# A change to a kernel

A Trainium2 kernel in Tile. Each change is traced through the code before it is run; then its result is given, and at the end why.

## The inputs

From the reference program:

~~~python
D_MODEL = 1024
BATCH = 1
SEQ = 512
DEPTH = 2
N_A = DEPTH // 2
N_B = DEPTH - N_A
CONV_WIDTH = 31
N_HEADS = 8
HEAD_DIM = 64
V_DIM = 2 * HEAD_DIM
QK_WIDTH = 2 * N_HEADS * HEAD_DIM
V_WIDTH = N_HEADS * V_DIM
N_BUCKETS = 32
MAX_DISTANCE = 128
Q_BLOCK = 128
N_EXPERTS = 16
N_GROUPS = 4
EXPERTS_PER_GROUP = N_EXPERTS // N_GROUPS
TOP_K = 2
D_EXPERT = 512
ALPHA = (2.0 * DEPTH) ** 0.25
BETA = (8.0 * DEPTH) ** -0.25
LN_EPS = 1e-5
kernel_name = "yoco_conformer_diffattn_grouped_moe"
_drawn_inputs = setup_inputs
def setup_inputs(seed: int = 0) -> dict:
    key = jax.random.key(seed)
    ks = jax.random.split(key, 32)
    nrm = jax.random.normal
    D, f32 = D_MODEL, jnp.float32
    w_kv_k = nrm(ks[9], (D, QK_WIDTH), f32) * D ** -0.5
    w_kv_v = nrm(ks[10], (D, V_WIDTH), f32) * D ** -0.5 * BETA
    return {
        "x": nrm(ks[0], (BATCH, SEQ, D), f32),
        "a_w_pw1": nrm(ks[1], (N_A, D, 2 * D), f32) * D ** -0.5,
        "a_b_pw1": 0.02 * nrm(ks[2], (N_A, 2 * D), f32),
        "a_w_dw": nrm(ks[3], (N_A, CONV_WIDTH, D), f32) * CONV_WIDTH ** -0.5,
        "a_b_dw": 0.02 * nrm(ks[4], (N_A, D), f32),
        "a_ln_g": 1.0 + 0.02 * nrm(ks[5], (N_A, D), f32),
        "a_ln_b": 0.02 * nrm(ks[6], (N_A, D), f32),
        "a_w_pw2": nrm(ks[7], (N_A, D, D), f32) * D ** -0.5 * BETA,
        "a_b_pw2": 0.02 * nrm(ks[8], (N_A, D), f32),
        "w_kv": jnp.concatenate([w_kv_k, w_kv_v], axis=1),
        "b_w_q": nrm(ks[11], (N_B, D, QK_WIDTH), f32) * D ** -0.5,
        "b_lambda": 0.1 * nrm(ks[12], (N_B, 4, HEAD_DIM), f32),
        "b_subln_g": 1.0 + 0.02 * nrm(ks[13], (N_B, V_DIM), f32),
        "b_w_o": nrm(ks[14], (N_B, V_WIDTH, D), f32) * V_WIDTH ** -0.5 * BETA,
        "rel_bias": 0.5 * nrm(ks[15], (N_BUCKETS, N_HEADS), f32),
        "ln_mix_g": 1.0 + 0.02 * nrm(ks[16], (DEPTH, D), f32),
        "ln_mix_b": 0.02 * nrm(ks[17], (DEPTH, D), f32),
        "ln_ffn_g": 1.0 + 0.02 * nrm(ks[18], (DEPTH, D), f32),
        "ln_ffn_b": 0.02 * nrm(ks[19], (DEPTH, D), f32),
        "router_w": nrm(ks[20], (D, N_EXPERTS), f32) * D ** -0.5,
        "router_bias": 0.01 * nrm(ks[21], (N_EXPERTS,), f32),
        "moe_w_gate": nrm(ks[22], (DEPTH, N_EXPERTS, D, D_EXPERT), f32) * D ** -0.5,
        "moe_w_up": nrm(ks[23], (DEPTH, N_EXPERTS, D, D_EXPERT), f32) * D ** -0.5,
        "moe_w_down": nrm(ks[24], (DEPTH, N_EXPERTS, D_EXPERT, D), f32) * D_EXPERT ** -0.5 * BETA,
    }
def setup_inputs(seed=0):
    import zlib
    import numpy as np
    out = dict(_drawn_inputs(seed))
    spreads = {}
    factors = {'a_b_pw1': 3.638, 'b_subln_g': 4.482}
    for name, (base, spread) in spreads.items():
        noise = np.random.default_rng([zlib.crc32(name.encode()), seed]).standard_normal(out[name].shape)
        drawn = base * np.exp(spread * noise) if base else spread * noise
        out[name] = __import__('jax').numpy.asarray(drawn.astype(out[name].dtype))
    for name, factor in factors.items():
        out[name] = (out[name] * factor).astype(out[name].dtype)
    return out
~~~

## The kernel

This version passes the check below. Parts that the changes do not touch are left out, as marked.

~~~python
import itertools
import math
from contextlib import ExitStack
import numpy as np
import concourse.bass as bass
import concourse.tile as tile
from concourse import mybir
from concourse._compat import with_exitstack
F32 = mybir.dt.float32
F32R = mybir.dt.float32r
F16 = mybir.dt.float16
I32 = mybir.dt.int32
# ... lines 13 to 15 left out
AX = mybir.AxisListType
PSUM = bass.MemoryType.PSUM
DRAM = bass.MemoryType.DRAM
P = 128
D = 1024
T = 512
NT = T // P
KC = D // P
TAPS = 31
HEADS = 8
E = 16
NG = 4
F = 512
EPS = 1e-5
ALPHA = 4.0 ** 0.25
# ... lines 31 to 37 stand in the diff
SEG_ORDER = (1, 4, 3, 0, 7, 5, 2, 6)
CV_BANKS = (4, 5, 6)
PE_BANKS = (0, 1, 2, 3)
STAT_BANKS = (2, 3, 7)
W1_LOW = 'VVGVGVVGVVVVVVVV'
HL_LOW = 'G'
W2_SLOT = (2, 3, 0, 1)
W2_LOW = 'VGGVGVGV'
LN_LOW = 'VVGGVVGG'
# ... lines 47 to 60 stand in the diff
    p = np.arange(P)
    c[:, C_ID:C_ID + P] = np.eye(P)
    c[:, C_TRI:C_TRI + P] = (p[:, None] < p[None, :])
    c[:, C_IOTA:C_IOTA + P] = p[None, :] + 1
    c[:, C_TID:C_TID + NT] = p[:, None] + P * np.arange(NT)[None, :]
    q = np.arange(4)
# ... lines 67 to 72 stand in the diff
    large = 16 + (np.log(nf / 16) / math.log(8.0) * 16).astype(np.int32)
    bucket = np.where(n < 16, n, np.minimum(large, 31))
    oh = np.zeros((33, L_REL), np.float32)
# ... lines 76 to 86 left out
    def add(self, eng, cost, fn, reads=(), writes=(), prio=0):
        i = len(self.todo)
        after = set()
# ... lines 90 to 126 left out
        self.tiles = tiles
# ... lines 128 to 139 left out
        self.buf, self.at = buf, 0
    def tile(self, shape):
        n = math.prod(shape[1:])
        v = self.buf[0:shape[0], self.at:self.at + n]
        self.at += n
        return v.rearrange("p (a b) -> p a b", b=shape[2]) if len(shape) == 3 else v
@with_exitstack
def trunk(ctx: ExitStack, tc, x, a_w_pw1, a_b_pw1, a_w_dw, a_b_dw, a_ln_g, a_ln_b, a_w_pw2, a_b_pw2,
# ... lines 148 to 151 left out
    V, A, G, S, PE = nc.vector, nc.scalar, nc.gpsimd, nc.sync, nc.tensor
    uid = [0]
    def nm(s):
        uid[0] += 1
        return f"{s}_{uid[0]}"
    cp = ctx.enter_context(tc.tile_pool(name="cp", bufs=1))
    ring = ctx.enter_context(tc.tile_pool(name="ring", bufs=1, reuse_waits="tile"))
# ... lines 159 to 167 left out
    dr = ctx.enter_context(tc.tile_pool(name="dr", bufs=1, space=DRAM))
    def pbank(tag, shape):
        p, n = psum[tag]
        return p.tile(shape, F32, tag=tag, name=nm(tag), bufs=n)
    def bank(shape):
        return pbank("mm", shape)
    def tbank(shape):
        return pbank("tp", shape)
    psum_plan(all=8)
    nxt, under_way = {}, []
# ... lines 178 to 183 left out
        return pool.tile(shape, F32, tag=tag, name=nm("raw"), bufs=n)
    def load(src, shape, raw=None):
        raw = place(shape) if raw is None else raw
        to = [(raw[:, i], part) for i, part in enumerate(src)] if isinstance(src, (list, tuple)) else [(raw, src)]
# ... lines 188 to 195 left out
    def parts(raw, first=V):
# ... lines 197 to 199 left out
        hi, lo = (ring.tile(list(src.shape), F32R, tag=t, name=nm(t), bufs=4) for t in ("hi", "lo"))
        split(hi, lo, src, low)
        return hi, lo
    def slots(pool):
# ... lines 204 to 209 left out
    def split(hi, lo, src, low=V):
# ... lines 211 to 213 left out
        PE.matmul(acc, sh, mh, start=first, stop=False)
        PE.matmul(acc, sh, ml, start=False, stop=False)
        return PE.matmul(acc, sl, mh, start=False, stop=last).ins
    xs = [dr.tile([T, D], F32, name=f"xs{i}") for i in range(2)]
# ... lines 218 to 220 left out
    ident = cp.tile([P, P], F32, name="ident")
    A.dma_start(ident, cst[:, C_ID:C_ID + P])
    cs = cp.tile([P, C_W - C_TID], F32, name="cs")
    G.dma_start(cs, cst[:, C_TID:C_W])
# ... lines 225 to 231 stand in the diff
    V.memset(ones, 1.0)
    zero = cp.tile([P, 1], F32, name="zero")
    V.memset(zero, 0.0)
    ones16 = cp.tile([P, P], F16, name="ones16")
# ... lines 236 to 238 left out
    with tc.tile_pool(name="wide0", bufs=1, reuse_waits="tile", side="right") as ip:
# ... lines 240 to 244 left out
    V.tensor_scalar(tidp, tid, 1.0, None, op0=ALU.add)
# ... lines 246 to 248 left out
    def piece_in(w, h):
        return w.rearrange("(h p j) f -> h p j f", h=2, j=4)[h]
    def transpose_tokens(dsts, src):
        for h in range(2):
            v, pt = channels(src, h), tbank([P, 4, P])
# ... lines 254 to 257 left out
    def negated_logits(l, dst, pl, mv, rs):
        _, gains, shifts = rterms[l]
        V.scalar_tensor_tensor(dst, gains, mv[:, 0:1], pl, op0=ALU.mult, op1=ALU.subtract)
        V.scalar_tensor_tensor(dst, dst, rs[:, 0:1], shifts, op0=ALU.mult, op1=ALU.subtract)
    def t4(name, shape, dt=F32):
        return cp.tile(shape, dt, tag=name, name=nm(name))
    def load_sigmoid(after):
# ... lines 265 to 273 stand in the diff
        def dve(cost, fn, reads=()):
            plan.add("DVE", cost, fn, reads, [rk])
        def ranks(rank, key, n):
            full = [P, n, 4, 4]
            before = R["before"][:, 0:n]
            plan.add("DVE", .06 + n / 60, lambda: V.tensor_tensor(
                before, key[:, :, None, :].to_broadcast(full), key[:, :, :, None].to_broadcast(full),
                op=ALU.subtract), [], [rk, "before"])
            plan.add("DVE", .06 + n / 60, lambda: V.tensor_tensor(
                before, before, tie4[:, None].to_broadcast(full), op=ALU.is_gt), [], [rk, "before"])
            plan.add("DVE", .06 + n / 60, lambda: V.tensor_reduce(rank, before, axis=AX.X, op=ALU.add),
                     ["before"], [rk])
# ... lines 286 to 296 left out
        done, pc = R["done"], R["pc"][:, :, 0:E]
# ... lines 298 to 304 left out
        dve(.08, lambda: V.scalar_tensor_tensor(pos[:, b], pc[:, b], 1.0, msk[:, b], op0=ALU.add, op1=ALU.mult),
            [("pc", b)])
        if last:
            def total():
# ... lines 309 to 315 stand in the diff
        V.tensor_scalar(pad, ips, 0.0, 4096.0, op0=ALU.is_equal, op1=ALU.mult)
        V.scalar_tensor_tensor(ix, ips, -1.0, pad, op0=ALU.add, op1=ALU.add)
    def select_tasks(plan, b, R, z, zk, banks, late):
        k = R.setdefault("picked", 0)
        R["picked"] += 1
        plan.add("DVE", .2, lambda: V.tensor_tensor(
            late["oh0"][:, b], iota1, R["pos"][:, b, 0:1].to_broadcast([P, P]), op=ALU.is_equal),
            [("route", b), "late"], [("oh", b), ("aT", 0)])
# ... lines 324 to 332 left out
        plan.add("DVE", .2, lambda: V.tensor_tensor(
            late["oh1"][:, b], iota1, R["pos"][:, b, 1:2].to_broadcast([P, P]), op=ALU.is_equal),
            [("route", b), "late"], [("oh1", b), ("aT", 1), "rel"])
        if k == NT - 1:
            ips = R["pc"][:, NT, E:E + 1]
# ... lines 338 to 340 left out
            plan.add("PE", .2, find, [("oh1", c) for c in range(NT)], [("pc", "ips")], 0)
            R["ix1"] = t4("ix1", [P, 1], I32)
            plan.add("DVE", .2, lambda: rows_of(R["ix1"], t4("pad1", [P, 1]), ips), [("pc", "ips")], ["ix1"])
            for h in range(2):
# ... lines 345 to 357 stand in the diff
        for k in (1, 2):
            V.tensor_tensor(g, g, gp[:, :, :, k - 1], op=ALU.subtract)
# ... lines 360 to 418 stand in the diff
            V.scalar_tensor_tensor(y[1][:, n], accs[n], R["last"][:, NT:NT + 1], y[0][:, n].bitcast(F32), op0=ALU.mult,
                                   op1=ALU.subtract)
            if not n:
                for b in range(NT):
                    V.tensor_scalar(to[:, b], iota1, R["last"][:, b:b + 1], None, op0=ALU.is_equal)
    def last_added(plan, b, src, dst, dk, banks, y, to, on_pe=False):
# ... lines 425 to 433 left out
                plan.add("DVE", .6, lambda c=c, bank_=bank_: V.tensor_tensor(dst[:, c], src[:, c], bank_, op=ALU.add),
                         [bkey], dk[n], 0)
    def norm_tasks(plan, b, r, hks, how, gains, gkeys, then=None, summed=None):
        add = plan.add
# ... lines 438 to 452 left out
            add("DVE", .07, lambda: V.scalar_tensor_tensor(nr, mv[:, 0:1], -1.0, rs, op0=ALU.mult, op1=ALU.mult),
                [mk, rk], [("nr", b)])
        for n, rv in enumerate(halves):
            c = slice(512 * n, 512 * (n + 1))
            if how[n] == "F":
                add("DVE", .66, lambda rv=rv, c=c, n=n: V.scalar_tensor_tensor(
                    rv, src[n], mv[:, 0:1], gains[0][:, c], op0=ALU.subtract, op1=ALU.mult),
                    [mk, *gkeys[:1], *sks[n]], hks[n])
                add("DVE", .66, lambda rv=rv, c=c: V.scalar_tensor_tensor(
                    rv, rv, rs, gains[1][:, c], op0=ALU.mult, op1=ALU.add), [rk, *gkeys[1:]], hks[n])
            else:
                add("ACT", .71, lambda rv=rv, n=n: A.activation(rv, src[n], AF.Identity, scale=rs[:, 0:1],
                                                                bias=nr[:, 0:1]), [rk, ("nr", b), *sks[n]], hks[n])
                for k, (e, op) in enumerate(zip(how[n], (ALU.mult, ALU.add))):
                    name, eng, cost = dict(V=("DVE", V, .6), G=("POOL", G, 1.2))[e]
                    add(name, cost, lambda rv=rv, c=c, k=k, eng=eng, op=op: eng.tensor_tensor(
                        rv, rv, gains[k][:, c], op=op), gkeys[k:k + 1], hks[n], NORM_PRIO)
            if then:
# ... lines 471 to 477 stand in the diff
            ways.append([*order[2:4], order[-1], *order[4:], *order[:2]])
            st.callback(ways.pop)
            xg_bufs = {}
            def onehot(pcol, n=1):
                oh = mp.tile([P, NT, P], F16, tag="oh", name=nm("oh"), bufs=3)
                full = [P, NT, n, P // n]
                nxt["hot"] = V.tensor_tensor(oh.rearrange("p b (n s) -> p b n s", n=n),
                                             iota1[:, None, None, 0:P // n].to_broadcast(full),
                                             pcol[:, :, :, None].to_broadcast(full), op=ALU.is_equal).ins
                return oh
            def slot_rows(ips, n, tag="ix", bufs=8):
                pad = mp.tile([P, 4], F32, tag="pad", name=nm("pad"))
# ... lines 490 to 501 stand in the diff
                t = mp.tile([P, 4], F32, tag="sgt", name=nm("sgt"))
                V.tensor_scalar(t[:, :n], gps[:, :, 2], 2.0 ** -24, None, op0=ALU.mult)
                V.scalar_tensor_tensor(t[:, :n], gps[:, :, 1], 2.0 ** -12, t[:, :n], op0=ALU.mult, op1=ALU.add)
                V.tensor_tensor(sg[:, :n], t[:, :n], gps[:, :, 0], op=ALU.add)
                return sg
            def gather(ixcol, i):
                if i % 2 not in xg_bufs:
                    xg_bufs[i % 2] = mp.tile([P, D], F32, name=f"xg{i}_{l}", bufs=1)
                    G.memset(xg_bufs[i % 2], 0.0)
                xg = xg_bufs[i % 2]
                G.indirect_dma_start(out=xg, out_offset=None, in_=xsrc[:, :],
                                     in_offset=bass.IndirectOffsetOnAxis(ap=ixcol, axis=0),
                                     bounds_check=T - 1, oob_is_err=False)
                return xg
            def half_view(t):
                return t[:, :].rearrange("t (h c) -> (t h) c", h=2)
            def gather_halves(ixcol, i):
                xg = xg_bufs[i % 2]
                G.indirect_dma_start(out=xg[:, 0:512], out_offset=None, in_=half_view(xsrc),
                                     in_offset=bass.IndirectOffsetOnAxis(ap=ixcol, axis=0),
                                     bounds_check=2 * T - 1, oob_is_err=False)
                return xg
            def new_xt():
                return [mp.tile([P, KC, P], F32R, tag=t, name=nm(t)) for t in ("xgh", "xgl")]
            def transposed(xg, to=None):
                xh, xl = to or new_xt()
                transpose_tokens(lambda h, pt: split(xh[:, 4 * h:4 * h + 4], xl[:, 4 * h:4 * h + 4], pt), xg)
                return xh, xl
# ... lines 530 to 536 left out
            def halves_out(w, third=V):
                raws = w if isinstance(w, list) else loads_out(w)
                return [parts(r.rearrange("p a b -> p (a b)").rearrange("p (j d) -> p j d", j=2), third if h else V)
                        for h, r in enumerate(raws)]
# ... lines 541 to 550 left out
            def gated(w, xT, between=None, sg=None):
                g = project(*xT, halves_in(w), between)
                if sg is None:
                    sg = mp.tile([P, F], F32, tag="sg", name=nm("sg"), bufs=1)
                A.activation(sg, g, AF.Silu)
                return sg
            def product(w, xT, sg):
                u = project(*xT, halves_in(w))
                V.tensor_tensor(sg, sg, u, op=ALU.mult)
                return sg
            def turned(hh):
                hT = mp.tile([P, 4, P], F32R, tag="hTh", name=nm("hTh"), bufs=1)
                hL = mp.tile([P, 4, P], F32R, tag="hTl", name=nm("hTl"), bufs=1)
                hv = hh.rearrange("t (p j) -> t j p", j=4)
                pt = tbank([P, 4, P])
                for j in range(4):
                    PE.transpose(pt[:, j], hv[:, j], ident)
                split(hT, hL, pt)
                return hT, hL
            def new_y():
                return mp.tile([P, D], F32, tag="y", name=nm("y"), bufs=Y_BUFS)
            def expert_out(wd, hT, hL, ixcol, gcol, y=None, third=V):
                wdp = halves_out(wd, third)
                y = new_y() if y is None else y
                accs = product_out(wdp, hT, hL)
                for n in range(2):
                    A.activation(y[:, n * 512:(n + 1) * 512], accs[n], AF.Copy, scale=gcol)
                G.indirect_dma_start(out=ydst[:, :], out_offset=bass.IndirectOffsetOnAxis(ap=ixcol, axis=0),
                                     in_=y, in_offset=None, bounds_check=T - 1, oob_is_err=False,
                                     compute_op=ALU.add)
            def product_out(wdp, hT, hL):
                accs = [bank([P, 512]) for _ in range(2)]
                for h in range(2):
                    for j in range(2):
                        wh, wl = wdp[h][j]
                        k = 2 * h + j
                        for n in range(2):
                            c = slice(n * 512, (n + 1) * 512)
                            mm3(accs[n], hT[:, k], hL[:, k], wh[:, 0, c], wl[:, 0, c], k == 0, k == 3)
                return accs
            rows, gate = {}, {}
            def find_rows(es, ohs):
                ips = tbank([P, len(es)])
                for k, e in enumerate(es):
                    if e not in ohs:
                        ohs[e] = onehot(R["pos"][:, :, e:e + 1])
                    for b in range(NT):
                        PE.matmul(ips[:, k:k + 1], ohs[e][:, b], tidp[:, b:b + 1], start=(b == 0), stop=(b == NT - 1))
                t = slot_rows(ips, len(es))
                for k, e in enumerate(es):
                    rows[e] = t[:, k:k + 1]
            def find(es, ohs):
                fps = tbank([P, len(es), 4])
                for k, e in enumerate(es):
# ... lines 605 to 613 stand in the diff
                        for b in range(NT):
                            V.tensor_scalar(R["last"][:, b:b + 1], fps[:, k, 3:4], -float(P * b), None, op0=ALU.add)
                    gate[e] = t[:, k:k + 1]
                    rows.setdefault(e, ix[:, k:k + 1])
            xT, ohs = {}, {}
            def extra_block(j):
                def t(name, shape, dt=F32):
                    return mp.tile(shape, dt, tag=name, name=nm(name), bufs=1)
                nb = R["nb"]
                pre3 = mp.tile([P, NT, P], F16, tag="oh", name=nm("pre3"), bufs=3)
# ... lines 624 to 627 left out
                pre = t("pre", [P, E])
# ... lines 629 to 631 left out
                s1 = t("ovs1", [P, E])
                V.tensor_scalar(s1, pre, float(j), None, op0=ALU.is_le)
                hot = t("ovhot", [P, E])
                V.scalar_tensor_tensor(hot, pin, float(j), s1, op0=ALU.is_gt, op1=ALU.mult)
                ev = t("ovev", [P, 1])
                V.tensor_tensor(s1, hot, R["pi"], op=ALU.mult)
                V.tensor_reduce(ev, s1, axis=AX.X, op=ALU.add)
# ... lines 639 to 645 stand in the diff
                off = t("ovoff", [P, 1])
                V.tensor_reduce(off, s1, axis=AX.X, op=ALU.add)
                hot_b = hot[:, None, :].to_broadcast([P, NT, E])
                w3 = t("ovw3", [P, NT, E])
                pj = t("ovpj", [P, NT, 1])
                V.tensor_tensor(w3, R["pos"], hot_b, op=ALU.mult)
# ... lines 652 to 656 left out
                    V.tensor_tensor(w3, R["gp"][:, :, :, k], hot_b, op=ALU.mult)
                    V.tensor_reduce(gj32[:, :, k:k + 1], w3, axis=AX.X, op=ALU.add)
                V.tensor_copy(gj, gj32)
                oh = onehot(pj, 2)
                ips = tbank([P, 1])
                gps = tbank([P, 1, 3])
                for b in range(NT):
# ... lines 664 to 708 stand in the diff
                    blk = extra_block(j)
                    for k, w in enumerate(weights_of(blk["er"])):
                        v = w.rearrange("(p j) d -> p j d", j=4)
                        for i, raw in enumerate(kept[k]):
                            A.dma_start(raw, v[:, 2 * i:2 * (i + 1)] if k == 2 else piece_in(w, i))
# ... lines 714 to 780 stand in the diff
                        run_block(dict(ix=rows["mid"], sg=gate["mid"], xg=ahd["mid"]), kept)
                        run_extra(0)
                    under_way.clear()
            return accs
    def split_tasks(plan, hi, lo, src, n, hk, lk, sk, low="V", prio=0, lprio=None, after=None):
# ... lines 786 to 794 left out
    def rows_out(plan, l, b, z, zk, acc, turned, logit, rx, norm, last=False):
        add = plan.add
        zs = [slice(512 * n, 512 * (n + 1)) for n in range(2)]
        for n in range(2):
            add("DVE", .6, lambda n=n: V.scalar_tensor_tensor(
                z[:, zs[n]], z[:, zs[n]], ALPHA, acc[n][0], op0=ALU.mult, op1=ALU.add), [acc[n][1]], [(zk, n)])
        for n in range(2):
            pt, pk = turned[n]
# ... lines 803 to 828 left out
                add("DVE", .07, lambda: V.scalar_tensor_tensor(
                    norm["nr"], norm["mv", b][:, 0:1], -1.0, norm["rs", b], op0=ALU.mult, op1=ALU.mult), [nk], ["nr"])
# ... lines 831 to 838 left out
                add("DVE", .66, lambda zv=zv, n=n, k=k, at=at, op=op: V.scalar_tensor_tensor(
                    zv(), zv(), at()[:, 0:1], norm[k][:, zs[n]], op0=op, op1=ALU.mult if k == "g" else ALU.add),
                    [nk, "ln_" + k], [(zk, n)], 1)
        for to, prio in ((xs[l], 0), (ys[l], 2)):
# ... lines 843 to 856 left out
                        pieces[i].append([ring.tile([P, 2, 512], F32R, tag=t, name=nm(t), bufs=4) for t in ("hi", "lo")])
# ... lines 858 to 873 left out
    ma = ma_stack.enter_context(tc.tile_pool(name="m0a", bufs=1, reuse_waits="tile"))
# ... lines 875 to 879 left out
    hh = [ma.tile([P, T + TAPS - 1], F32R, name=nm("hh")) for _ in range(2)]
    hl = [ma.tile([P, T + TAPS - 1], F32R, name=nm("hl")) for _ in range(2)]
    prod = [ma.tile([P, T], F32, name=nm("prod")) for _ in range(3)]
# ... lines 883 to 900 left out
    plan = Plan()
    add = plan.add
# ... lines 903 to 959 left out
        add("DVE", .1, lambda: V.tensor_copy(vt, bk[7][:, 0:41]), [("bk", 7)], ["vt"], 1)
# ... lines 961 to 967 left out
            add("DVE", .2, lambda u=u, pt=pt: V.tensor_copy(wT[:, 4 * u:4 * u + 4, 0:TAPS], pt[:, :, 0:TAPS]),
                [("bk", 7)], [("wT", u)], 1)
# ... lines 970 to 1028 left out
            add("DVE", .67, lambda c=c, na=na: V.scalar_tensor_tensor(
                h[:, c, TAPS - 1:], bk[na], vt[:, c:c + 1], sig, op0=ALU.add, op1=ALU.mult),
                [("bk", na), "sig"], [("h", c)])
# ... lines 1032 to 1038 left out
                add("DVE", .1, lambda: V.tensor_copy(gc, bk[7][:, 320:352]), [("bk", 7)] + slab_in, ["gc"], 2)
# ... lines 1040 to 1049 left out
                add("DVE", .1, lambda: V.tensor_copy(sums, pw), [("bk", 7)], ["sums"], 9)
# ... lines 1051 to 1073 left out
        at, w = None, 0
# ... lines 1075 to 1116 left out
                        add("DVE", .72, lambda v=v, dst=dst: V.tensor_scalar(
                            dst, h[:, c, v:v + T], wT[:, c, v:v + 1], bias, op0=ALU.mult, op1=ALU.add),
                            hk + wk + ["vt"], [dk], prio)
                    else:
                        src = y[c] if at[0] == "y" else bk[at[1]]
                        add("DVE", .663, lambda v=v, dst=dst, src=src: V.scalar_tensor_tensor(
                            dst, h[:, c, v:v + T], wT[:, c, v:v + 1], src, op0=ALU.mult, op1=ALU.add),
                            hk + wk + [at], [dk], prio)
# ... lines 1125 to 1177 left out
    def change():
        ma_stack.close()
        mb = mb_stack.enter_context(tc.tile_pool(name="m0b", bufs=1, reuse_waits="tile"))
        more0[0] = (sm0.enter_context(raw_pool("right")), "a", 2)
        late.update(g=mb.tile([P, D], F32, name="g0"), b=mb.tile([P, D], F32, name="b0"))
        late.update({("rx", i): mb.tile([P, KC, P], F32, name=nm("rxT")) for i in range(2)})
        late["oh0"] = mb.tile([P, NT, P], F32, name=nm("oh0"))
        late["rel"] = mb.tile([33, HEADS], F32, name="rel")
        late["rh"] = mb.tile([P, 2, L_REL], F32, name="rh")
        late["oh1"] = late["rh"][:, 0, 0:256].bitcast(F16).rearrange("p (a b) -> p a b", b=P)
# ... lines 1188 to 1288 left out
    cb = cst_.enter_context(tc.tile_pool(name="cmb0", bufs=1, reuse_waits="tile"))
# ... lines 1290 to 1364 left out
    def change():
# ... lines 1366 to 1369 left out
        at = ats.enter_context(tc.tile_pool(name="m1a", bufs=1, reuse_waits="tile"))
# ... lines 1371 to 1640 left out
~~~

## The check

Each version is built for the chip and then run in the instruction-level simulator with its race detector on. The run must end, and the outputs must be finite and agree with the reference within bounds. A version can fail by a data race, a semaphore race, a deadlock, NaN or inf, wrong values, a read of memory that it has not written, or a refusal by the build. The simulator fills memory that was never written with NaN and refuses most reads of bytes that still belong to an earlier tile. Tile gives a tile its slot at its first write; tiles of one tag take their slots in the order in which the code first writes them, while other ready work may be reordered; a deadlock over slots is found when the kernel is built. The race detector takes semaphore waits and drains, with what follows from them, as order. Queue order serves between TensorE's matmuls and transposes, except in the row-tile case below; on another engine it does not order a compute instruction's write after an earlier compute instruction's read, whatever the distance. It also counts as data races, when nothing orders them, two engines on one PSUM bank and 32-partition quadrant, reads included; two matmuls from different row tiles of one tiling mode into one bank and quadrant; and two Pool instructions in which different Q7 cores both read or both write the same 16 partitions, the cores being counted from each operand's start partition. A wait on an engine's compute instruction covers its earlier compute instructions. Most reads of SBUF or PSUM bytes last written under another tensor's name are refused, padding included.

## Change 1, to the kernel above

~~~diff
--- before.py
+++ after.py
@@ -31,7 +31,7 @@
 LAM0 = 0.8 - 0.6 * math.exp(-0.3 * 1)
 BIG = 1.0e30
 MAX_EXTRA = 12
-FIRST = ((0, 0), (1, 0), (0, 1), (2, 0), (1, 1), (0, 2), (2, 1), (1, 2), (0, 3))
+FIRST = ((0, 0), (1, 0), (0, 1), (2, 0), (1, 1), (0, 2), (2, 1), (1, 2), (2, 2))
 RAW = 4
 W_LOW = "VV" * 16
 SEGS = {0: 'G31', 1: 'V31', 2: 'G31', 3: 'V31', 4: 'P31', 5: 'V31', 6: 'P24 V7', 7: 'V31'}
@@ -47,14 +47,19 @@
 PRI = {'x': 3, 'w1': 0, 'diag': 2, 'prod': 0, 'add': 4, 'turn': 3, 'w2': 6, 'bp2': 8, 'gw': 3, 'conv': 5, 'tiny': 2, 'hh': 1}
 LN_PARTS = ((3, 6, 2), (0, 4), (7, 1, 5))
 FIRST_NORM = ("F", "F", "F", "GG", "VV", "GV", "F", "GG")
-MID = 12
+STATIC = 3
+SMALL = range(8, 14)
+MID = 14
+BY_RANK = (14, 3, 4, 5, 6, 7, 15, 8, 9, 10, 11, 12, 13)
+CAP = [64 if i in SMALL else P for i in range(E)]
 NORM_PRIO = 1
 Y_BUFS = 1
 IN_FLIGHT = 3
 LAST = ("GG", "GG", "F", "F", "GG", "VV", "F", "F")
 C_ID, C_TRI, C_IOTA, C_TID, C_TIE, C_EXP = 0, 128, 256, 384, 388, 404
 C_HALF = 420
-C_W = 421
+C_KROW, C_CAP, C_THR, C_KCOL, C_ECOL, C_ORD = 421, 437, 453, 460, 461, 462
+C_W = 494
 L_REL = 384
 def shape_constants():
     c = np.zeros((P, C_W), np.float32)
@@ -67,6 +72,17 @@
     c[:, C_TIE:C_TIE + 16] = np.where(q[None, :] < q[:, None], -2.0 ** -126, 0.0).reshape(1, -1)
     c[:, C_EXP:C_EXP + E] = np.arange(E)[None, :]
     c[:, C_HALF] = (p >= 64) - 2.0
+    e = np.arange(E)
+    c[:, C_KROW:C_KROW + E] = np.where(e < STATIC, -1e5, -e)
+    c[:, C_CAP:C_CAP + E] = CAP
+    c[:, C_THR:C_THR + 7] = 64 * np.arange(7)
+    c[:, C_KCOL] = np.where(p % E < STATIC, 1e6, -(p % E))
+    c[:, C_ECOL] = p % E
+    for q in range(2 * E):
+        for i in range(E):
+            v = (0 if i == q % E else 99) if q % E < STATIC else 99 if i < STATIC else BY_RANK.index(i)
+            c[q, C_ORD + E * (q // E) + i] = v
+            c[q, C_ORD + E * (1 - q // E) + i] = 99
     rel = 255 - np.arange(L_REL)
     n = np.maximum(rel, 0)
     nf = np.maximum(n, 1).astype(np.float32)
@@ -225,7 +241,8 @@
     tid = cs[:, 0:NT]
     tie4 = cs[:, C_TIE - C_TID:C_TIE - C_TID + 16].rearrange("p (a b) -> p a b", a=4)
     eidx = cs[:, C_EXP - C_TID:C_EXP - C_TID + E]
-    halfm2 = cs[:, C_HALF - C_TID:C_HALF - C_TID + 1]
+    halfm2, krow, caps, thr, kcol, ecol, ordt = (cs[:, a - C_TID:a - C_TID + n] for a, n in (
+        (C_HALF, 1), (C_KROW, E), (C_CAP, E), (C_THR, 7), (C_KCOL, 1), (C_ECOL, 1), (C_ORD, 2 * E)))
     mhalf = cp.tile([P, 8], F32, name="mhalf")
     V.memset(mhalf, -0.5)
     ones = cp.tile([P, P], F32, name="ones")
@@ -265,9 +282,11 @@
         A.activation(cp.tile([P, 1], F32, tag="sgl", name=nm("sgl")), after, AF.Sigmoid)
     def route_tasks(plan, b, R, room):
         if not R:
-            R.update({k: t4(k, [P, NT, E]) for k in ("aff", "sel", "o1", "pos")}, msk=t4("msk", [P, NT, E], F16),
+            pg = t4("pg", [P, NT, 2, E])
+            R.update({k: t4(k, [P, NT, E]) for k in ("aff", "sel", "o1")}, msk=t4("msk", [P, NT, E], F16),
+                     pg=pg, pos=pg[:, :, 0],
                      rank=t4("rank", [P, NT, NG, 4]), gs=t4("gs", [P, NT, NG]), gr=t4("grank", [P, NT, NG]),
-                     before=t4("before", [P, NG, 4, 4]), cnt=t4("cnt", [P, E]), pc=room)
+                     before=t4("before", [P, NG, 4, 4]), cnt=t4("cnt", [P, 2, E]), pc=room)
         aff, sel, o1, pos, msk, rank, gs, gr = (R[k] for k in ("aff", "sel", "o1", "pos", "msk", "rank", "gs", "gr"))
         g4 = lambda t: t[:, b].rearrange("p (g e) -> p g e", g=NG)
         rk = ("route", b)
@@ -309,7 +328,7 @@
                 for c in range(NT):
                     PE.matmul(pc[:, NT], ones16, msk[:, c], start=(c == 0), stop=(c == NT - 1))
             plan.add("PE", .2, total, [("route", c) for c in done], [("pc", NT)], 1)
-            plan.add("DVE", .07, lambda: V.tensor_copy(R["cnt"], pc[:, NT]), [("pc", NT)], ["cnt"], 2)
+            plan.add("DVE", .07, lambda: V.tensor_copy(R["cnt"], pc[:, NT, None, :].to_broadcast([P, 2, E])), [("pc", NT)], ["cnt"], 2)
             plan.add("ACT", 1.3, lambda: A.activation(cp.tile([P, 1], F32, tag="sgl", name=nm("sgl")), aff[:, b, 0:1],
                                                       AF.Silu), [rk], ["table"], 3)
     def rows_of(ix, pad, ips):
@@ -345,13 +364,43 @@
                 ks = slice(4 * h, 4 * h + 4)
                 split_tasks(plan, *(Later(lambda i=i, ks=ks: R["xT0"][:, i, ks]) for i in range(2)), banks[h][0], 512,
                             ("xT0", 0, h), ("xT0", 1, h), [banks[h][1], "xT0"])
-    def route_gates(R):
-        g, m1 = R["o1"], t4("gm1", [P, NT, 1])
+    def arrange(R, bank, room, pool):
+        def t(name, shape, dt=F32):
+            return pool.tile(shape, dt, tag=name, name=nm(name), bufs=1)
+        g, m1, pg, n = R["o1"], t4("gm1", [P, NT, 1]), R["pg"], 2 * E
         V.tensor_tensor(g, R["aff"], R["msk"], op=ALU.mult)
         V.tensor_reduce(m1, g, axis=AX.X, op=ALU.add)
         V.reciprocal(m1, m1)
         V.tensor_scalar(m1, m1, 1.0 / ALPHA, None, op0=ALU.mult)
-        V.tensor_tensor(g, g, m1.to_broadcast([P, NT, E]), op=ALU.mult)
+        V.tensor_tensor(pg[:, :, 1], g, m1.to_broadcast([P, NT, E]), op=ALU.mult)
+        pb, pt = bank([P, 512]), bank([P, NT, P])
+        PE.matmul(pb[0:n, 160:161], R["cnt"].rearrange("p a e -> p (a e)"), ident[:, 0:1], start=True, stop=True)
+        for b in range(NT):
+            PE.transpose(pt[0:n, b], pg[:, b].rearrange("p a e -> p (a e)"), ident)
+        pgT = room[0:n, 0:512].rearrange("p (b t) -> p b t", b=NT)
+        A.activation(pgT, pt[0:n], AF.Copy)
+        kr, hot = (R[k].rearrange("p a b c -> p (a b c)")[0:n, 0:m] for k, m in (("before", E), ("rank", n)))
+        kc, rank = t("kc", [n, 2]), t("krk", [n, 1])
+        V.scalar_tensor_tensor(kr, R["cnt"][0:n, 0], 16.0, krow[0:n], op0=ALU.mult, op1=ALU.add)
+        V.tensor_copy(kc[:, 1:2], pb[0:n, 160:161])
+        V.scalar_tensor_tensor(kc[:, 0:1], kc[:, 1:2], 16.0, kcol[0:n], op0=ALU.mult, op1=ALU.add)
+        V.tensor_scalar(kr, kr, kc[:, 0:1], None, op0=ALU.is_gt)
+        V.tensor_reduce(rank, kr, axis=AX.X, op=ALU.add)
+        V.tensor_scalar(hot, ordt[0:n], rank[:, 0:1], None, op0=ALU.is_equal)
+        PE.matmul(pb[:, 128:144], ecol[0:E].to_broadcast([E, P]), hot[0:E, 0:E], start=True, stop=True)
+        for b in range(NT):
+            PE.matmul(pb[:, n * b:n * (b + 1)], pgT[:, b], hot, start=True, stop=True)
+        PE.matmul(pb[:, 144:160], kc[0:E, 1:2].to_broadcast([E, P]), hot[0:E, 0:E], start=True, stop=True)
+        pii, pi = t4("pii", [P, E], I32), t4("pi", [P, E])
+        V.tensor_copy(pii, pb[:, 128:144])
+        slots, gates = R["sel"], R["aff"]
+        for k, to in enumerate((slots, gates)):
+            A.activation(to, pb[:, 0:n * NT].rearrange("p (b a e) -> p b a e", a=2, e=E)[:, :, k], AF.Copy)
+        V.tensor_copy(pi, pb[:, 128:144])
+        R.update(pos=slots, gates=gates, pi=pi, pii=pii, over=t("ovr", [P, E]))
+        V.tensor_tensor(R["over"], pb[:, 144:160], caps, op=ALU.subtract)
+    def gate_parts(R):
+        g = R["gates"]
         gp = t4("gp", [P, NT, E, 4], F16)
         V.tensor_copy(gp[:, :, :, 3], tidp[:, :, None].to_broadcast([P, NT, E]))
         V.tensor_copy(gp[:, :, :, 0], g)
@@ -360,59 +409,22 @@
             V.tensor_scalar(g, g, 4096.0, None, op0=ALU.mult)
             V.tensor_copy(gp[:, :, :, k], g)
         R["gp"] = gp
-        cnt = R["cnt"]
-        nb = t4("nb", [P, E])
-        nb2 = t4("nb2", [P, E])
-        V.tensor_scalar(nb, cnt, float(P), None, op0=ALU.is_gt)
-        for k in range(1, 6):
-            V.tensor_scalar(nb2, cnt, float(P + 64 * k), None, op0=ALU.is_gt)
-            V.tensor_tensor(nb, nb, nb2, op=ALU.add)
-        R["nb"] = nb
-    def bring_forward(R, pool):
+    def beyond_first(R, pool):
         def t(name, shape, dt=F32):
             return pool.tile(shape, dt, tag=name, name=nm(name), bufs=1)
-        nb, n = R["nb"], E - MID
-        over, sc, hot, h1, stay, pi = (t(k, [P, E]) for k in ("bfo", "bfs", "bfh", "bf1", "bfn", "bfp"))
-        mx, has, at = t("bfx", [P, 1]), t("bfa", [P, 1]), slice(MID, MID + 1)
-        V.tensor_scalar(sc, eidx, MID - .5, None, op0=ALU.is_gt)
-        V.scalar_tensor_tensor(over, nb, 0.0, sc, op0=ALU.is_gt, op1=ALU.mult)
-        V.tensor_scalar(sc, eidx, -1.0, float(E), op0=ALU.mult, op1=ALU.add)
-        V.tensor_tensor(sc, sc, over, op=ALU.mult)
-        V.tensor_reduce(mx, sc, axis=AX.X, op=ALU.max)
-        V.scalar_tensor_tensor(hot, sc, mx[:, 0:1], over, op0=ALU.is_equal, op1=ALU.mult)
-        V.tensor_scalar(has, mx, 0.0, None, op0=ALU.is_gt)
-        V.tensor_copy(h1, hot)
-        V.scalar_tensor_tensor(h1[:, at], hot[:, at], 1.0, has, op0=ALU.add, op1=ALU.subtract)
-        V.tensor_scalar(stay, hot, -1.0, 1.0, op0=ALU.mult, op1=ALU.add)
-        def change(a, k, tag):
-            rest = list(a.shape[3:])
-            full = [P, k, n] + rest
-            m = lambda v: (v[:, None, MID:E, None] if rest else v[:, None, MID:E]).to_broadcast(full)
-            old, new = t(tag + "o", [P, k, 1] + rest, a.dtype), t(tag + "n", [P, k, 1] + rest)
-            prod = pool.tile([P, NT, P], F16, tag="oh", name=nm("prod"), bufs=3).rearrange("p a b -> p (a b)")
-            prod = prod.bitcast(F32)[:, 0:math.prod(full[1:])]
-            prod = prod.rearrange("p (b e k) -> p b e k", b=k, e=n) if rest else prod.rearrange("p (b e) -> p b e", b=k)
-            G.tensor_copy(old, a[:, :, at])
-            G.tensor_tensor(prod, a[:, :, MID:E], m(h1), op=ALU.mult)
-            if rest:
-                V.tensor_reduce(new[:, :, 0], prod.rearrange("p b e k -> p b k e"), axis=AX.X, op=ALU.add)
-            else:
-                V.tensor_reduce(new, prod, axis=AX.X, op=ALU.add)
-            G.tensor_tensor(prod, old.to_broadcast(full), m(hot), op=ALU.mult)
-            G.tensor_tensor(a[:, :, MID:E], a[:, :, MID:E], m(stay), op=ALU.mult)
-            G.tensor_tensor(a[:, :, MID:E], a[:, :, MID:E], prod, op=ALU.add)
-            G.tensor_copy(a[:, :, at], new)
-        V.tensor_copy(pi, eidx)
-        for a, k, tag in ((pi[:, None], 1, "bfi"), (nb[:, None], 1, "bfb"), (R["pos"], NT, "bfq"), (R["gp"], NT, "bfg")):
-            change(a, k, tag)
-        V.tensor_tensor(nb[:, at], nb[:, at], has, op=ALU.subtract)
-        nx, nxi, pii = t("bfr", [P, 2]), t4("nxi", [P, 2], I32), t4("pii", [P, E], I32)
+        over, nb, has, nx, nxi = R["over"], t("nb", [P, E]), t("has", [P, 1]), t("nx", [P, 2]), t4("nxi", [P, 2], I32)
+        full = [P, E, 7]
+        many = pool.tile([P, NT, P], F16, tag="oh", name=nm("many"), bufs=3).rearrange("p a b -> p (a b)")
+        many = many.bitcast(F32)[:, 0:7 * E].rearrange("p (e k) -> p e k", k=7)
+        V.tensor_tensor(many, over[:, :, None].to_broadcast(full), thr[:, None, :].to_broadcast(full), op=ALU.is_gt)
+        V.tensor_reduce(nb, many, axis=AX.X, op=ALU.add)
+        V.tensor_scalar(has, nb[:, MID:MID + 1], 0.0, None, op0=ALU.is_gt)
+        V.tensor_tensor(nb[:, MID:MID + 1], nb[:, MID:MID + 1], has, op=ALU.subtract)
         V.tensor_reduce(nx[:, 0:1], nb, axis=AX.X, op=ALU.add)
         V.tensor_tensor(nx[:, 1:2], nx[:, 0:1], has, op=ALU.add)
         V.tensor_scalar(nx[:, 1:2], nx[:, 1:2], 0.0, None, op0=ALU.is_gt)
         V.tensor_copy(nxi, nx)
-        V.tensor_copy(pii, pi)
-        R.update(nxi=nxi, pi=pi, pii=pii, has=has)
+        R.update(nxi=nxi, has=has, nb=nb)
     def last_parts(R, accs, y, to):
         for n in range(2):
             A.activation(y[0][:, n], accs[n], AF.Copy, scale=R["last"][:, NT:NT + 1])
@@ -471,7 +483,7 @@
                 then(n)
     def raw_pool(side=None):
         return tc.tile_pool(name=nm("raw"), bufs=1, reuse_waits="tile", **({"side": side} if side else {}))
-    def moe(l, R, xsrc, ydst, more, order, pre):
+    def moe(l, R, xsrc, ydst, more, order, first):
         with ExitStack() as st:
             mp = st.enter_context(tc.tile_pool(name=f"moe{l}", bufs=2, reuse_waits="tile"))
             under_way.clear()
@@ -490,12 +502,12 @@
                 ix = mp.tile([P, 4], I32, tag=tag, name=nm(tag), bufs=bufs)
                 rows_of(ix[:, :n], pad[:, :n], ips)
                 return ix
-            def half_rows(ips, tag):
+            def half_rows(ips, n, tag="ix", bufs=8):
                 pad = mp.tile([P, 4], F32, tag="pad", name=nm("pad"))
-                ix = mp.tile([P, 1], I32, tag=tag, name=nm(tag), bufs=1)
-                V.tensor_scalar(pad[:, 0:1], ips, 0.0, 4096.0, op0=ALU.is_equal, op1=ALU.mult)
-                V.tensor_scalar(pad[:, 0:1], pad[:, 0:1], halfm2[:, 0:1], None, op0=ALU.add)
-                V.scalar_tensor_tensor(ix, ips, 2.0, pad[:, 0:1], op0=ALU.mult, op1=ALU.add)
+                ix = mp.tile([P, 4], I32, tag=tag, name=nm(tag), bufs=bufs)
+                V.tensor_scalar(pad[:, :n], ips, 0.0, 4096.0, op0=ALU.is_equal, op1=ALU.mult)
+                V.tensor_scalar(pad[:, :n], pad[:, :n], halfm2[:, 0:1], None, op0=ALU.add)
+                V.scalar_tensor_tensor(ix[:, :n], ips, 2.0, pad[:, :n], op0=ALU.mult, op1=ALU.add)
                 return ix
             def slot_gates(gps, n, tag="sgate", bufs=8):
                 sg = mp.tile([P, 4], F32, tag=tag, name=nm(tag), bufs=bufs)
@@ -605,9 +617,10 @@
                     for b in range(NT):
                         PE.matmul(fps[:, k], ohs[e][:, b], R["gp"][:, b, MID if e == "mid" else e], start=(b == 0),
                                   stop=(b == NT - 1))
-                t, ix = slot_gates(fps, len(es)), slot_rows(fps[:, :, 3], len(es))
+                t = slot_gates(fps, len(es))
+                ix = (half_rows if es[0] in SMALL else slot_rows)(fps[:, :, 3], len(es))
                 if "mid" in es:
-                    rows["mid"] = half_rows(fps[:, es.index("mid"), 3:4], "midix")
+                    rows["mid"] = half_rows(fps[:, es.index("mid"), 3:4], 1, "midix", 1)[:, 0:1]
                 for k, e in enumerate(es):
                     if e == E - 1:
                         V.tensor_copy(R["last"][:, NT:NT + 1], t[:, k:k + 1])
@@ -639,7 +652,8 @@
                 ei = t("ovei", [P, 1], I32)
                 V.tensor_copy(ei, ev)
                 er = nc.values_load(ei[0:1, 0:1], engines=(ET.Activation,), min_val=0, max_val=E - 1)
-                V.tensor_scalar(s1, pre, -64.0, float(P + 64 * j), op0=ALU.mult, op1=ALU.add)
+                V.tensor_scalar(s1, pre, -64.0, float(64 * j), op0=ALU.mult, op1=ALU.add)
+                V.tensor_tensor(s1, s1, caps, op=ALU.add)
                 V.scalar_tensor_tensor(s1[:, MID:MID + 1], R["has"], 64.0, s1[:, MID:MID + 1], op0=ALU.mult,
                                        op1=ALU.add)
                 V.tensor_tensor(s1, s1, hot, op=ALU.mult)
@@ -664,45 +678,57 @@
                     PE.matmul(ips, oh[:, b], tidp[:, b:b + 1], start=(b == 0), stop=(b == NT - 1))
                 for b in range(NT):
                     PE.matmul(gps[:, 0], oh[:, b], gj[:, b], start=(b == 0), stop=(b == NT - 1))
-                ix = half_rows(ips, "ovix")
+                ix = half_rows(ips, 1, "ovix", 1)
                 sg = slot_gates(gps, 1, "ovsg", 1)
                 xg = gather_halves(ix[:, 0:1], MID + 3)
                 return dict(er=er, ix=ix[:, 0:1], sg=sg[:, 0:1], xg=xg)
             def weights_of(er):
                 return [w[l, bass.ds(er, 1)].rearrange("o a b -> (o a) b") for w in (moe_w_gate, moe_w_up, moe_w_down)]
-            def run_block(blk, w):
-                pt, v = tbank([P, 4, P]), blk["xg"][:, 0:512].rearrange("t (p j) -> t j p", j=4)
-                for j in range(4):
-                    PE.transpose(pt[:, j], v[:, j], ident)
-                xs = blk["xg"][:, 512:1024].rearrange("p (a b) -> p a b", a=4)
-                A.activation(xs, pt, AF.Copy)
+            def both_in(xs, w, between=None):
                 acc = bank([P, F])
                 for k in range(KC):
                     h, j = k // 4, k % 4
+                    if k == 4 and between:
+                        between()
                     for at_, wm in ((64, w[0]), (0, w[1])):
                         PE.matmul(acc[at_:at_ + 64], xs[:, j, 64 * h:64 * (h + 1)], wm[h][:, j], start=(k == 0),
                                   stop=(k == KC - 1))
-                y = new_y()
-                hh = y[0:64, 0:F]
+                return acc
+            def turned_halves(xg, xs):
+                pt, v = tbank([P, 4, P]), xg[:, 0:512].rearrange("t (p j) -> t j p", j=4)
+                for j in range(4):
+                    PE.transpose(pt[:, j], v[:, j], ident)
+                A.activation(xs, pt, AF.Copy)
+                return xs
+            def small_product(w, xs, between=None):
+                acc = both_in(xs, w, between)
+                hh = mp.tile([P, F], F32, tag="sg", name=nm("sg"), bufs=1)[0:64]
                 A.activation(hh, acc[64:128], AF.Silu)
                 V.tensor_tensor(hh, hh, acc[0:64], op=ALU.mult)
+                return hh
+            def small_turned(hh, hs):
                 pt, v = tbank([P, 4, 64]), hh.rearrange("t (p j) -> t j p", j=4)
                 for j in range(4):
                     PE.transpose(pt[:, j], v[:, j], ident[0:64, 0:64])
-                hs = mp.tile([P, NT, P], F16, tag="oh", name=nm("hs"), bufs=3).rearrange("p a b -> p (a b)")
-                hs = hs.bitcast(F32).rearrange("p (a b) -> p a b", a=4)
                 A.activation(hs, pt, AF.Copy)
+                return hs
+            def small_out(w, hs, yo, ixcol, gcol):
                 acc = bank([P, 512])
-                wd = [r.rearrange("p a b -> p (a b)").rearrange("p (j d) -> p j d", j=2) for r in w[2]]
+                wd = [r.rearrange("p a b -> p (a b)").rearrange("p (j d) -> p j d", j=2) for r in w]
                 for k in range(4):
                     for n in range(2):
                         PE.matmul(acc[64 * n:64 * (n + 1)], hs[:, k], wd[k // 2][:, k % 2, 512 * n:512 * (n + 1)],
                                   start=(k == 0), stop=(k == 3))
-                yo = y[:, 512:1024]
-                A.activation(yo, acc, AF.Copy, scale=blk["sg"])
-                G.indirect_dma_start(out=half_view(ydst), out_offset=bass.IndirectOffsetOnAxis(ap=blk["ix"], axis=0),
+                A.activation(yo, acc, AF.Copy, scale=gcol)
+                G.indirect_dma_start(out=half_view(ydst), out_offset=bass.IndirectOffsetOnAxis(ap=ixcol, axis=0),
                                      in_=yo, in_offset=None, bounds_check=2 * T - 1, oob_is_err=False,
                                      compute_op=ALU.add)
+            def run_block(blk, w):
+                xs = turned_halves(blk["xg"], blk["xg"][:, 512:1024].rearrange("p (a b) -> p a b", a=4))
+                y = new_y()
+                hs = mp.tile([P, NT, P], F16, tag="oh", name=nm("hs"), bufs=3).rearrange("p a b -> p (a b)")
+                hs = small_turned(small_product(w[:2], xs), hs.bitcast(F32).rearrange("p (a b) -> p a b", a=4))
+                small_out(w[2], hs, y[:, 512:1024], blk["ix"], blk["sg"])
             def run_extra(j):
                 n_ovf = nc.values_load(R["nxi"][0:1, 0:1], min_val=0, max_val=MAX_EXTRA)
                 with tc.If(n_ovf > j):
@@ -714,67 +740,104 @@
                     run_block(blk, kept)
                     if j + 1 < MAX_EXTRA:
                         run_extra(j + 1)
-            at, kept = {}, []
-            def weight(k, e):
-                w = (moe_w_gate, moe_w_up, moe_w_down)[k]
-                if pre:
-                    return [pre.pop(0), pre.pop(0) if pre else
-                            load(piece_in(w[l, e], 1), [P, 4, F])]
-                if e < MID:
-                    return w[l, e]
+            at, kept, ahead, pre = {}, [], {}, {}
+            for i, piece in enumerate(first):
+                pre.setdefault(FIRST[i // 2], []).append(piece)
+            def weight_ap(k, e):
+                if e < STATIC:
+                    return (moe_w_gate, moe_w_up, moe_w_down)[k][l, e]
                 if e not in at:
                     at[e] = nc.values_load(R["pii"][0:1, e:e + 1], engines=(ET.SP,), min_val=0, max_val=E - 1)
-                v = weights_of(at[e])[k]
-                if e > MID:
-                    return v
-                kept.append((loads_out if k == 2 else loads_in)(v))
-                return kept[-1]
+                return weights_of(at[e])[k]
+            def weight(k, e):
+                if (k, e) in ahead:
+                    return ahead.pop((k, e))
+                got = pre.pop((k, e), [])
+                w = weight_ap(k, e) if len(got) < 2 else None
+                if k == 2:
+                    v = w.rearrange("(p j) d -> p j d", j=4) if len(got) < 2 else None
+                    got = got + [load(v[:, 2 * h:2 * h + 2], [P, 2, D]) for h in range(len(got), 2)]
+                else:
+                    got = got + [load(piece_in(w, h), [P, 4, F]) for h in range(len(got), 2)]
+                if e == MID:
+                    kept.append(got)
+                return got
+            def weights_both(e):
+                ws = [weight_ap(k, e) for k in range(2)]
+                got = [[load(piece_in(w, h), [P, 4, F]) for w in ws] for h in range(2)]
+                return [[g[k] for g in got] for k in range(2)]
             groups = {1: [1, 4, 5], 2: [6, 7], 3: [8, 9], 5: [10, 11], 7: [12, 13], 9: [14, 15, "mid"]}
-            sg = {}
+            sg, hh, hT = {}, {}, {}
             R["last"] = t4("last", [P, NT + 1])
             xT[0], rows[1] = (R["xT0"][:, 0], R["xT0"][:, 1]), R["ix1"]
             ahd = {1: gather(rows[1], 1)}
-            for e in (0, 2, 3):
+            for e in (0, 2):
                 ohs[e] = onehot(R["pos"][:, :, e:e + 1])
-            sg[0] = gated(weight(0, 0), xT[0])
-            find_rows([0, 2, 3], ohs)
+            def turn_x(e):
+                if e in SMALL:
+                    xs = mp.tile([P, KC, P], F32R, tag="xgl", name=nm("xgl")).bitcast(F32)
+                    xT[e] = turned_halves(ahd[e], xs[:, 0:4])
+                else:
+                    xT[e] = transposed(ahd[e])
+            def turn_h(e):
+                if e in SMALL:
+                    hs = mp.tile([P, 4, P], F32R, tag="hTh", name=nm("hTh"), bufs=1).bitcast(F32)
+                    hT[e] = small_turned(hh[e], hs.rearrange("p a b -> p (a b)")[:, 0:256].rearrange("p (a b) -> p a b", a=4))
+                else:
+                    hT[e] = turned(hh[e])
+            def first_part(e, between=None):
+                if e in SMALL:
+                    hh[e] = small_product(weights_both(e), xT[e], between)
+                else:
+                    sg[e] = gated(weight(0, e), xT[e], between)
+            first_part(0)
+            find_rows([0, 2], ohs)
             for e in range(E):
                 if e + 1 < E:
-                    xT[e + 1] = transposed(ahd[e + 1])
+                    turn_x(e + 1)
                 for i in range(e + 2, min(e + 4, E)):
-                    if e == MID and i == e + 3:
-                        ahd["mid"] = gather_halves(rows["mid"], i)
-                    elif i in rows and i not in ahd:
-                        ahd[i] = gather(rows[i], i)
+                    if i in rows and i not in ahd:
+                        ahd[i] = (gather_halves if i in SMALL else gather)(rows[i], i)
+                if e == MID:
+                    ahd["mid"] = gather_halves(rows["mid"], 0)
                 turned_x = nxt["low"]
-                with tc.issue_after(nxt["hot"]) if e == 0 else ExitStack():
-                    hh, hT = product(weight(1, e), xT[e], sg[e]), []
+                if e not in SMALL:
+                    with tc.issue_after(nxt["hot"]) if e == 0 else ExitStack():
+                        hh[e] = product(weight(1, e), xT[e], sg[e])
+                if e == 0:
+                    with tc.issue_after(turned_x):
+                        arrange(R, bank, new_y(), mp)
+                        gate_parts(R)
+                        ohs[3] = onehot(R["pos"][:, :, 3:4])
                 for i in groups.get(e, ()):
                     if i == "mid":
                         beyond = mp.tile([P, NT, 1], F32, tag="mid", name=nm("mid"), bufs=1)
                         V.tensor_scalar(beyond, R["pos"][:, :, MID:MID + 1], -float(P), None, op0=ALU.add)
                         ohs[i] = onehot(beyond, 2)
                     else:
-                        ohs[i] = onehot(R["pos"][:, :, i:i + 1])
+                        ohs[i] = onehot(R["pos"][:, :, i:i + 1], 2 if i in SMALL else 1)
                 if e + 1 < E:
-                    sg[e + 1] = gated(weight(0, e + 1), xT[e + 1], lambda: hT.append(turned(hh)))
+                    first_part(e + 1, lambda: turn_h(e))
                 else:
-                    hT.append(turned(hh))
+                    turn_h(e)
                     nxt["turned"] = nxt["high"]
                 if e == 0:
                     with tc.issue_after(turned_x):
-                        route_gates(R)
                         find([0, 2, 3], ohs)
                 if e in groups:
                     find(groups[e], ohs)
                 if e == 2:
                     with tc.issue_after(turned_x):
-                        bring_forward(R, mp)
-                if e < E - 1:
-                    expert_out(weight(2, e), *hT[0], rows[e], gate[e])
+                        beyond_first(R, mp)
+                if e in SMALL:
+                    small_out(weight(2, e), hT[e], new_y()[:, 512:1024], rows[e], gate[e])
+                elif e < E - 1:
+                    expert_out(weight(2, e), *hT[e], rows[e], gate[e])
                 else:
-                    accs = product_out(halves_out(weight(2, e), G), *hT[0])
+                    accs = product_out(halves_out(weight(2, e), G), *hT[e])
                 if e == MID:
+                    for k in (1, 2):
+                        ahead[k, E - 1] = weight(k, E - 1)
                     under_way.clear()
                     some = nc.values_load(R["nxi"][0:1, 1:2], min_val=0, max_val=1)
                     with tc.If(some > 0):
~~~

### Trace

1. The diff, in order.
- `FIRST` swaps its last pair (0,3) for (2,2).
- Constants: `STATIC`, `SMALL`, `BY_RANK`, `CAP`; `MID` 12 to 14; `C_W` 421 to 494, with seven new column ranges filled and viewed.
- `route_tasks`: `pos` becomes `pg[:, :, 0]`; `cnt` becomes [P,2,E].
- `arrange` and `gate_parts` replace `route_gates`: two `bank` tiles, a `y` tile as `room`, scratch in `before`, `rank`, `sel`, `aff`.
- `beyond_first` replaces `bring_forward`, using one `oh` tile.
- `half_rows` takes n columns; `find` picks it for small groups; `extra_block` offsets by `caps`.
- `run_block` is cut into `both_in`, `turned_halves`, `small_product`, `small_turned`, `small_out`; its `hh` moves from `y` to tag `sg`.
- `weight` returns loaded lists; `ahead` and `pre` are dicts; the expert loop gains small experts and two loads before the If.

2. Constant columns. 421+16=437, +16=453, +7=460, 461, 462, +32=494=`C_W`. `cs` is [P, C_W - C_TID] and is loaded by `cst[:, C_TID:C_W]`, so every new view is written.

3. Does `hot` form a permutation? Row q=0 has `kcol`=1e6, no `kr` is larger, its rank is 0, and its table has 0 only at column 0. Row 5 with the largest dynamic count has rank 0, and `BY_RANK.index(14)`=0 puts it at column 14. Row 21 holds the gate of expert 5 and uses columns 16 to 31. Static columns of `kr` carry -1e5 and never outrank a dynamic expert. Ranks run 0 to 12 against 13 entries. The matrix is a block-diagonal permutation.

4. PSUM in `arrange`. `pb` takes column 160 (partitions 0..31), then 128..143, 0..127 and 144..159, each matmul with start and stop both true on disjoint columns. The Trainium skill's PSUM page says a starting matmul clears bits, not data, so earlier columns survive. The K=16 and K=32 operands all start at partition 0, one row tile. The K=128 matmul comes before the rest through `kc`, `rank` and `hot`. Each DVE read has one PSUM input. `pt[0:n]` is fully written by four transposes before ACT copies it.

5. Is `pg` wholly written before it is transposed? Half 0 comes from the routing `pos[:, b]` for all four b, half 1 from `V.tensor_tensor(pg[:, :, 1], ...)`. `room` is a `y` tile, free before `expert_out` of expert 0 writes its own; with `Y_BUFS = 1` the order holds.

6. Tag `oh`, three slots. At e=0: `ohs[0]`, `ohs[2]`, `ohs[3]`, all read by `find([0, 2, 3], ohs)`. At e=1: three, then `find`. At e=2: two, then `many`, whose 7*16=112 floats fit in 256. At e=9: three. No waiter precedes its releaser.

7. Gathers. At e=0 only 2 is in `rows`; at e=1 expert 3 is, by `find`; `turn_x(3)` runs at e=2. At e=6 the loop covers 8 and 9, both found at e=3. `gather_halves(rows["mid"], 0)` at e=14 reuses buffer 0, whose expert 14 was turned at e=13. Half rows give 2*(t+1)-2=2t below partition 64 and 2t+1 above, matching `half_view`. Padding lands beyond 2T-1 and is dropped.

8. Overflow. `over > 64k` for k=0..6 covers 512-64=448=7 blocks. `has` takes one block off `MID` and adds 64 to its offset, agreeing with `beyond` at `-float(P)`.

9. Raw weights. At e=14 the six `kept` pieces and four ahead pieces are live together before the If. The slot count is in left-out lines, so nothing is concluded from it.

10. Tag `sg`, one slot. Writers: `gated`, by `tag="sg", name=nm("sg"), bufs=1`, and now `small_product`, by `mp.tile([P, F], F32, tag="sg", name=nm("sg"), bufs=1)[0:64]`. At e=7, `first_part(8, ...)` runs `both_in`, which calls `turn_h(7)` at k=4; that reads the old `sg` before `small_product` takes a new tile. At e=10 the same holds with `turn_h(10)`. At e=13, `gated` for 14 passes `between` to `project` before taking `sg`. These trips are in order if `project` calls `between`, which is in left-out lines.

11. What holds `sg` when the If is reached? At e=14, `product(weight(1, 14), xT[14], sg[14])` returns the tile as `hh[14]`. Then `first_part(15, lambda: turn_h(14))`: 15 is not in `SMALL`, so `sg[15] = gated(...)`, and its Silu writes the single slot. `expert_out` for 14 does not touch it. Then `with tc.If(some > 0):` calls `run_block(dict(ix=rows["mid"], ...), kept)`, hence `small_product(w[:2], xs)`, which takes a second `sg` tile whose first write is `A.activation(hh, acc[64:128], AF.Silu)`.

12. When is `sg[15]` released? Its readers are `hh[e] = product(weight(1, e), xT[e], sg[e])` and `turn_h(e)` at e=15, both written after the If. The write inside the If waits for them, and they follow the block. The old body used `hh = y[0:64, 0:F]`, and `y` had no later reader, so this wait is new.

13. Could expert 15's product be moved in front of the If? Its weights are loaded early by `ahead[k, E - 1] = weight(k, E - 1)`, so its data could be ready. But the If is a control-flow block scheduled as one discrete unit, and an escape needs the matmuls, the DVE product and the transposes of the next iteration all hoisted above it. No printed line does so. The cycle is in the instruction graph whatever the value of `some`, so it is met at build. `run_extra(0)` would ask for `sg` again in the same position.

14. Remaining places. `hTh` (one slot) is not taken in the If, since `run_block` uses `oh` for `hs`. `new_y` in the If waits only on expert 14's scatter, issued earlier. `xgl` is not taken there either, because `xs` lies in the gather buffer's second half. Only `sg` is held across.

15. Weighing. The arithmetic, PSUM use and indices close on the printed lines. The one fault is the single `sg` slot: `sg[15]` is held across the If, while the If's body asks for the same slot. The forecast is a deadlock over slots found when the kernel is built; the remaining doubt is whether the scheduler may place expert 15's product ahead of the block.

Verdict before the run: it deadlocks (chance of passing: 9 in 100).

### Result

The version deadlocked.

~~~text
DeadlockException: Deadlock detected!
Tile hi_967_5977 (needed by I-5979, InstActivation from kernel.py::227) is waiting for a slot of tag 'hi' of pool 'ring' (bufs=4); all of that tag's slots are held by hi_955_5926, hi_957_5930, hi_959_5934, hi_961_5938.
Tile sg_640_4236 (needed by I-4210, BassTileConditionalBlock from kernel.py::843) is waiting for a slot of tag 'sg' of pool 'moe0' (bufs=1); all of that tag's slots are held by sg_618_4134.
If the tiles on a line above must be live at the same time, raise bufs= for their tag or give some of them another tag.
  line 1700, in kernel: with tile.TileContext(nc) as tc:
~~~

## Trying a fix

Steps 11 to 13 found this: `sg_618` is expert 15's gate, `sg_640` the tile that `run_block` asks for within the If. The `hi` line follows: the four held are likely expert 15's up-weights. A repair needs other storage there; half of `y` is free.

~~~diff
--- before.py
+++ after.py
@@ -701,7 +701,8 @@
                 A.activation(xs, pt, AF.Copy)
                 return xs
-            def small_product(w, xs, between=None):
+            def small_product(w, xs, between=None, hh=None):
                 acc = both_in(xs, w, between)
-                hh = mp.tile([P, F], F32, tag="sg", name=nm("sg"), bufs=1)[0:64]
+                if hh is None:
+                    hh = mp.tile([P, F], F32, tag="sg", name=nm("sg"), bufs=1)[0:64]
                 A.activation(hh, acc[64:128], AF.Silu)
                 V.tensor_tensor(hh, hh, acc[0:64], op=ALU.mult)
@@ -728,5 +729,6 @@
                 y = new_y()
                 hs = mp.tile([P, NT, P], F16, tag="oh", name=nm("hs"), bufs=3).rearrange("p a b -> p (a b)")
-                hs = small_turned(small_product(w[:2], xs), hs.bitcast(F32).rearrange("p (a b) -> p a b", a=4))
+                hs = small_turned(small_product(w[:2], xs, hh=y[0:64, 0:F]),
+                                  hs.bitcast(F32).rearrange("p (a b) -> p a b", a=4))
                 small_out(w[2], hs, y[:, 512:1024], blk["ix"], blk["sg"])
             def run_extra(j):
~~~

The If no longer asks for `sg`, so expert 15's gate can stay in the slot until its product after the block. `y[0:64, 0:F]` and `y[:, 512:1024]` do not overlap, and `y` waits only for expert 14's scatter. No tile or space is added. What remains is a fault the build had hidden, chiefly the live raw pieces of experts 14 and 15, or wrong values in the new ordering; the printed arithmetic closes. Chance of passing: 80 in 100.

The patched version passed the check.

The run confirms that the `sg` request was the fault and that the `hi` wait went with it; the patched version was not run on a chip. The patch cures the fault and takes back only one small part of the change, the move of `run_block`'s `hh` from `y` to tag `sg`. "`y` waits only for expert 14's scatter" holds for the first `run_block`; with `Y_BUFS = 1` each extra block waits for the scatter before it. That the `hi` holders are up-weights stays a guess.

## Why change 1 failed

A conditional block is scheduled as one unit. It cannot start while a slot that it needs has a holder released only by instructions that must come after it, and the value of `some` plays no part. Being written later does not by itself put them there, since other ready work may be reordered. Here the order is forced: `sg[15]` is released only after `turned(hh[e])` of expert 15, which writes a `tp` tile taken by `tbank`. Tiles of one tag are first written in code order, so the block's own `tp` tiles, such as those taken in `turned_halves` and `small_turned`, come first.

Before the change these lines were protected by `hh = y[0:64, 0:F]`: the block takes a `y` tile anyway.

On a chip. The build stops while the instructions are being ordered, so no program exists and nothing reaches a chip.

The trace in hindsight. Steps 11 and 12 decided it and hold.

Step 1 is false in "seven new column ranges": six are new (`C_KROW`, `C_CAP`, `C_THR`, `C_KCOL`, `C_ECOL`, `C_ORD`), as step 2's own additions show; `C_HALF` is old. Step 14 is false in "Only `sg` is held across": `xT[15]` and the four `ahead` pieces also cross the If, though the body asks for no tile of theirs.

The result settles the doubt in steps 13 and 15: expert 15's product was not placed ahead of the block. Steps 9 and 10 left the raw slot count and `project` open, as they rest on left-out lines; the patched version passed with both as they were.

To carry over. When a conditional block takes a tile of some tag, check whether tiles written before the block and still used after it leave the block enough of that tag's slots, and whether that later use can be placed ahead of the block.
